# A change to a kernel

A Trainium2 kernel in Tile. Each change is traced through the code before it is run; then its result is given, and at the end why.

## The inputs

From the reference program:

~~~python
D_MODEL = 2048
BATCH = 1
SEQ = 512
DEPTH = 1
CHUNK = 64
MEM_TOKENS = 256
NORM_EPS = 1e-6
GDN_HEAD_DIM = 128
GDN_WIDTH = D_MODEL // 2
GDN_HEADS = GDN_WIDTH // GDN_HEAD_DIM
GDN_CONV = 4
GDN_COLS = 4 * GDN_WIDTH + 2 * GDN_HEADS
RWKV_HEAD_DIM = 64
RWKV_WIDTH = D_MODEL - GDN_WIDTH
RWKV_HEADS = RWKV_WIDTH // RWKV_HEAD_DIM
RWKV_DECAY_RANK = 64
RWKV_AAA_RANK = 64
RWKV_GATE_RANK = 160
RWKV_GN_EPS = 64e-5
RWKV_COLS = 3 * RWKV_WIDTH + RWKV_DECAY_RANK + RWKV_AAA_RANK + RWKV_GATE_RANK
IN_PROJ_COLS = GDN_COLS + RWKV_COLS
XA_HEADS = 4
XA_HEAD_DIM = D_MODEL // XA_HEADS
D_FF = 4 * D_MODEL
kernel_name = "hybrid_gdn_rwkv7_xattn_block"
~~~

The reference program's inputs, by name, type and shape:

~~~text
x: float32 [1, 512, 2048]
mem: float32 [1, 256, 2048]
norm_mix: float32 [1, 2048]
w_in: float32 [1, 2048, 7472]
gdn_conv_w: float32 [1, 4, 3072]
gdn_A_log: float32 [1, 8]
gdn_dt_bias: float32 [1, 8]
gdn_norm_w: float32 [1, 128]
rwkv_mu: float32 [1, 3360]
rwkv_w0: float32 [1, 1024]
rwkv_w2: float32 [1, 64, 1024]
rwkv_a0: float32 [1, 1024]
rwkv_a2: float32 [1, 64, 1024]
rwkv_g2: float32 [1, 160, 1024]
rwkv_k_k: float32 [1, 1024]
rwkv_k_a: float32 [1, 1024]
rwkv_r_k: float32 [1, 16, 64]
rwkv_ln_w: float32 [1, 1024]
rwkv_ln_b: float32 [1, 1024]
w_out: float32 [1, 2048, 2048]
norm_xattn: float32 [1, 2048]
norm_mem: float32 [1, 2048]
xattn_wq: float32 [1, 2048, 2048]
xattn_wk: float32 [1, 2048, 2048]
xattn_wv: float32 [1, 2048, 2048]
xattn_wo: float32 [1, 2048, 2048]
norm_mlp: float32 [1, 2048]
mlp_w_up: float32 [1, 2048, 8192]
mlp_w_down: float32 [1, 8192, 2048]
norm_final: float32 [2048]
~~~

## The kernel

This version passes the check below. Parts that the changes do not touch are left out, as marked.

~~~python
import math
from contextlib import ExitStack
import numpy as np
import concourse.bass as bass
import concourse.tile as tile
from concourse import mybir
F32 = mybir.dt.float32
F32R = mybir.dt.float32r
AF = mybir.ActivationFunctionType
ALU = mybir.AluOpType
AX = mybir.AxisListType
PSUM = bass.MemoryType.PSUM
DRAM = bass.MemoryType.DRAM
P = 128
T = 512
M = 256
KD = 16
GH = 8
NIN = 59
C = math.exp(-0.5)
CST = {}
# ... lines 22 to 28 stand in the diff
PRM = {}
_off = 0
for _n, _w in (("norm_mix", 16), ("norm_xattn", 16), ("norm_mem", 16), ("norm_mlp", 16),
               ("norm_final", 16), ("mu", 27), ("w0", 8), ("a0", 8), ("kk", 8), ("ka", 8),
               ("rk", 8), ("lnw", 8), ("lnb", 8), ("conv", 96), ("gnw", 1), ("dtb", 1),
# ... lines 34 to 37 left out
def constants():
    c = np.zeros((P, NCST), np.float32)
    def put(name, a):
        o, w = CST[name]
        c[:, o:o + w] = a
    i = np.arange(P)
    put("ident", np.eye(P))
    put("ones", 1.0)
    j = np.arange(64)
    st = (j[:, None] < j[None, :]).astype(np.float32)
    inc = (j[:, None] <= j[None, :]).astype(np.float32)
    put("mA", np.tile(np.concatenate([st, inc], 1), (2, 1)))
    def level(n, s):
        a = np.arange(n)
        blk = a[:, None] // (2 * s) == a[None, :] // (2 * s)
        return (blk & (a[:, None] % (2 * s) >= s) & (a[None, :] % (2 * s) < s)).astype(np.float32)
    put("lv64", np.concatenate([np.tile(level(64, 16 << l), (2, 1)) for l in range(2)], 1))
# ... lines 55 to 62 stand in the diff
    es = ExitStack()
    pc = es.enter_context(tc.tile_pool(name="pc", bufs=1))
    pd = es.enter_context(tc.tile_pool(name="pd", bufs=1, space=DRAM))
    ps = es.enter_context(tc.tile_pool(name="ps", bufs=1, space=PSUM))
    pw = es.enter_context(tc.tile_pool(name="pw", bufs=1))
    pa = es.enter_context(tc.tile_pool(name="pa", bufs=1))
    pq_cm = tc.tile_pool(name="pq", bufs=1)
    pq = pq_cm.__enter__()
    prm = pc.tile([P, NPRM], F32, name="prm")
    nc.sync.dma_start(prm, I["prm"])
    NC0 = 256
    cst0 = pc.tile([P, NC0], F32, name="cst0")
    cst = pq.tile([P, NCST - NC0], F32, name="cst")
    def K(name):
        o, w = CST[name]
        return cst0[:, o:o + w] if o < NC0 else cst[:, o - NC0:o - NC0 + w]
    def col(name, i=0):
        o, w = PRM[name]
        return prm[:, o + i:o + i + 1]
    def cols(name):
# ... lines 83 to 96 stand in the diff
        PE.matmul(o, l, r, start=start, stop=stop)
    def rsq(o, x, scale, eps):
        S.activation(o, x, AF.Ln, bias=eps, scale=scale)
        S.activation(o, o, AF.Exp, scale=-0.5)
    def split(src, hi, lo, gain=None):
        if gain is None:
            S.copy(hi, src)
            V.tensor_tensor(out=lo, in0=src, in1=hi.bitcast(F32), op=ALU.subtract)
        else:
            S.activation(hi, src, AF.Copy, scale=gain)
            V.scalar_tensor_tensor(out=lo, in0=src, scalar=gain, in1=hi.bitcast(F32),
# ... lines 108 to 110 left out
    def wraw():
        wcnt[0] += 1
        return tile_of(pw, [P, 1024], F32, "wraw", f"wraw{wcnt[0]}", NWR)
    def wsplit():
        scnt[0] += 1
        return (tile_of(pw, [P, 1024], F32R, "whi", f"whi_{scnt[0]}", NWS),
                tile_of(pw, [P, 1024], F32R, "wlo", f"wlo_{scnt[0]}", NWS))
    def wload(src):
        raw = wraw()
        nc.sync.dma_start(raw if len(src.shape) == 2 else raw.rearrange("p (a b) -> p a b", b=P), src)
# ... lines 121 to 123 left out
    def gemm(pt, wsrc, nk, hi, lo):
        for h in range(nk // 8):
            wh, wl = wload(wsrc[:, h * 1024:(h + 1) * 1024] if nk > 8 else wsrc)
            for kk in range(8):
                k = h * 8 + kk
                sl = slice(kk * P, (kk + 1) * P)
# ... lines 130 to 132 left out
    clock = dict.fromkeys(("PE", "DVE", "ACT", "POOL", "SP"), 0.0)
    landed, seen, slot, holder, turns = {}, {}, {}, {}, {}
    state = {"table": "", "dma": 0.0, "shape": None}
    CROSS = 150.0
    def tile_of(pool, shape, dt, tag, nm, bufs):
        t = pool.tile(shape, dt, tag=tag, name=nm, bufs=bufs)
        turns[tag] = turns.get(tag, -1) + 1
        slot[t.tensor.name] = (tag, turns[tag] % bufs)
        holder[tag, turns[tag] % bufs] = t.tensor.name
        return t
# ... lines 143 to 147 left out
    class Lane:
        def __init__(self, eng, key, wait=0.0, margin=0.0):
            self.eng, self.key, self.slack = eng, key, (wait, margin)
        def __getattr__(self, nm):
            def op(*a, **k):
                aps = [x for x in list(a) + [k[n] for n in sorted(k) if n != "out"] if isinstance(x, bass.AP)]
                out = k["out"] if "out" in k else aps.pop(0)
                return self.key, nm, getattr(self.eng, nm), a, k, out, aps, self.slack
            return op
    SL, SM = Lane(nc.sync, "SP", wait=6000.0), Lane(nc.sync, "SP", margin=2500.0)
    DV, AC, GS, TE, SY = (Lane(e, k) for e, k in ((V, "DVE"), (S, "ACT"), (GP, "POOL"), (PE, "PE"), (nc.sync, "SP")))
    def cost(op):
        eng, nm, _, a, k, out, ins, _ = op
        n = out.free_size()
# ... lines 162 to 168 stand in the diff
                return sw + (110 if sh[0] > 64 else 40)
            if sh == (64, 64):
                return sw + (32 if op[5].tensor.name[:2] in ("ri", "gi", "pa", "pv", "pu", "pw", "pk") else 59)
            return sw + (115 if sh[0] < 128 and n == 128 else 2 * max(n * 0.84, 114))
        if eng == "DVE":
            if nm == "memset":
                return 60 + 0.3 * n
            if nm == "tensor_scalar":
                return 210 + 0.45 * n
            if nm == "tensor_tensor_scan":
                return 90 + 2.2 * n
            return 190 + 1.05 * n if nm == "scalar_tensor_tensor" else 154 + 1.05 * n
        if eng == "ACT":
            need = {AF.Tanh: "e", AF.Ln: "l", AF.Exp: "e"}.get(a[2] if len(a) > 2 else None)
            return (140 + 0.885 * n + 80 * sum(isinstance(x, bass.AP) for x in k.values())
                    + (40 if len(a) > 2 else 0) + (1283 if need and need != state["table"] else 0))
        if eng == "POOL":
            return 116 + 0.75 * n if nm == "memset" else 235 + 2.3 * n
        return 100.0
    def start(op):
        eng, out = op[0], where(op[5])
        t = clock[eng]
        for b, log in [(where(i), landed) for i in op[6]] + [(out, landed), (out, seen)]:
            x, by = log.get(b, (0.0, eng))
            if eng == "SP" and by == "DMA" and b == out and log is landed:
                continue
            t = max(t, x + op[7][0] + (0.0 if by == eng else CROSS))
        return t
    def issue(op):
# ... lines 198 to 203 stand in the diff
            size = math.prod(out.shape) * 4
            state["dma"] = max(state["dma"], t + 330) + size / 300
            t, eng = max(state["dma"] + 700, t + 2900) + slack[1], "DMA"
        else:
            t += d
            clock[eng] = t
        if eng == "PE":
            state["shape"] = None if ins[0].dtype == F32R else (ins[0].partition_size(), ins[0].free_size())
        if eng == "ACT" and len(a) > 2 and a[2] in (AF.Tanh, AF.Ln, AF.Exp):
            state["table"] = "l" if a[2] == AF.Ln else "e"
        landed[where(out)] = (t, eng)
        for i in ins:
            b = where(i)
            if seen.get(b, (0.0, 0))[0] < t:
                seen[b] = (t, eng)
    events = set()
    chains = []
    def chain(gen, rank, done=None):
        chains.append([gen, rank, done, None, None])
    def after(*ev):
        return lambda: ev in events
    def run():
        while chains:
            best = None
            for c in list(chains):
                while c[3] is None:
                    if c[4] is not None:
# ... lines 231 to 235 left out
                    except StopIteration:
                        chains.remove(c)
                        if c[2] is not None:
                            events.add(c[2])
# ... lines 240 to 244 left out
                if c[3] is None:
# ... lines 246 to 248 left out
                if best is None or key < best[0]:
                    best = (key, c)
            if best is None:
                assert not chains or any(c[4] is None or c[4]() for c in chains), "stuck"
# ... lines 253 to 256 left out
    def rsq_(o, x, scale, eps, bias=None):
        yield AC.activation(o, x, AF.Ln, bias=eps, scale=scale)
        if bias is None:
# ... lines 260 to 262 left out
    def split_(src, hi, lo, gain=None):
        if gain is None:
            yield AC.copy(hi, src)
            yield DV.tensor_tensor(out=lo, in0=src, in1=hi.bitcast(F32), op=ALU.subtract)
        else:
            yield AC.activation(hi, src, AF.Copy, scale=gain)
            yield DV.scalar_tensor_tensor(out=lo, in0=src, scalar=gain, in1=hi.bitcast(F32),
                                          op0=ALU.mult, op1=ALU.subtract)
    lock = []
# ... lines 272 to 274 left out
        hi, lo = (tile_of(pm, [P, 512], F32R, t, f"{t}_{pt.tensor.name}", 1) for t in ("sumh", "suml"))
        yield from split_(sq, hi, lo)
        yield TE.matmul(pt, which, lo, start=True, stop=False)
        yield TE.matmul(pt, which, hi, start=False, stop=True)
        lock.pop()
    def act_tile(nm, dt=F32R):
# ... lines 281 to 285 left out
    pm_cm = tc.tile_pool(name="pm", bufs=1)
    pm = pm_cm.__enter__()
    cnt = [0]
    def tl(tag, w=512, bufs=1, shape=None):
        cnt[0] += 1
        return tile_of(pm, shape or [P, w], F32, tag, f"{tag}_{cnt[0]}", bufs)
# ... lines 292 to 311 left out
    def rawload(i):
# ... lines 313 to 315 left out
        o = raws[i] if len(wq[i][1].shape) == 2 else raws[i].rearrange("p (a b) -> p a b", b=M)
        return SY.dma_start(o, wq[i][1])
    def loader():
        w = nm = 0
        for i, (kind, _) in enumerate(wq):
            yield lambda: i in raws
            if kind == "w":
                if w in (2, 3):
                    hi, lo = (tile_of(pm, [P, 1024], F32R, t, f"w{t}", 1) for t in ("BK", "AR", "GA", "GB")[2 * w - 4:2 * w - 2])
# ... lines 325 to 329 left out
                if w in piece:
                    yield after("piece", w)
                    yield from split_(raws[i][:, 512:], hi[:, 512:], lo[:, 512:])
                else:
                    yield from split_(raws[i], hi, lo)
# ... lines 335 to 337 left out
            else:
                yield from (memory if kind == "m" else squares)(nm % 4, raws[i])
                nm += 1
# ... lines 341 to 344 left out
    def consts():
        yield lambda: len(xr) == KD
        yield SY.dma_start(cst0, I["cst"][:, 0:NC0])
        yield SY.dma_start(cst, I["cst"][:, NC0:])
        events.add(("consts",))
    def late(i):
        yield lambda: len(xr) == KD and i - 1 in raws
        yield rawload(i)
    def pieces():
        for i in piece:
            halves[i] = hi, lo = wsplit()
            yield from split_(piece[i], hi[:, 0:512], lo[:, 0:512])
            events.add(("piece", i))
    def half(i):
        return lambda: i in halves and (i not in piece or ("piece", i) in events)
    xhi, xlo = [], []
    acc = tl("r")
# ... lines 362 to 368 stand in the diff
            hi, lo = act_tile(f"xhi{k}"), act_tile(f"xlo{k}")
            yield from split_(xr[k], hi, lo, col("norm_mix", k))
            xhi.append(hi)
            xlo.append(lo)
            if k + XA < KD:
                yield xload(k + XA)
    def xsum():
        yield AC.activation(rstd[:, 0:1], b_one, AF.Ln)
        for k in range(KD):
            yield lambda: len(xhi) > k
            if k == 0:
                yield AC.activation(acc, xr[k], AF.Square)
            else:
                sq = short()
                yield AC.activation(sq, xr[k], AF.Square)
                yield DV.tensor_tensor(out=acc, in0=acc, in1=sq, op=ALU.add)
        yield after("consts")
        pt = psb("pss", "scr", 1)
        yield TE.matmul(pt, ones, acc, start=True, stop=True)
        yield from rsq_(rstd, pt, 1.0 / 2048, b_eps6)
    dp = pq.tile([P, 28], F32, name="dp")
    omu, nA = dp[:, 0:27], dp[:, 27:28]
    hw0, ha0, hka, hgnw, hconv = (cols(n) for n in ("w0", "a0", "ka", "gnw", "conv"))
    onesr = pq.tile([P, P], F32R, name="onesr")
    bonesr = pq.tile([P, P], F32R, name="bonesr")
    def derived():
        yield DV.tensor_scalar(out=omu, in0=cols("mu"), scalar1=-1.0, scalar2=1.0, op0=ALU.mult, op1=ALU.add)
        for t in (hw0, ha0, hka, hgnw, hconv):
            yield DV.tensor_scalar(out=t, in0=t, scalar1=0.5, scalar2=None, op0=ALU.mult)
        yield after("consts")
        yield DV.tensor_copy(onesr, ones)
        yield DV.memset(bonesr.bitcast(F32), 0.0)
        for h in (slice(0, 64), slice(64, 128)):
            yield DV.tensor_copy(bonesr[h, h], ones[h, h])
    ybuf = [pm.tile([P, 515], F32, name=f"y{i}") for i in range(NY)]
    yfree = list(range(NY))
    ys = {}
    def evict(n, pt):
        yield after("rstd")
        yield lambda: bool(yfree)
        b = yfree.pop(0)
        yield DV.tensor_tensor(out=ybuf[b][:, 3:515], in0=pt, in1=rstd, op=ALU.mult)
        ys[n] = b
        events.add(("py", n))
    def gemm_(pts, his, los, first, nk=KD, left=None):
        w = len(pts)
        for h in range(nk // 8):
            for j in range(w):
                yield half(first + h * w + j)
            for kk in range(8):
                k = h * 8 + kk
                sl = slice(kk * P, (kk + 1) * P)
# ... lines 421 to 423 left out
                for j, pt in enumerate(pts):
                    wh, wl = halves[first + h * w + j]
                    yield TE.matmul(pt, wh[:, sl], his[k], start=(k == 0), stop=False)
# ... lines 427 to 433 left out
    def projections():
# ... lines 435 to 453 left out
        for i, (n, h) in enumerate(kpo):
# ... lines 455 to 460 left out
            for k in range(8 * h, 8 * h + 8):
                yield lambda: len(mhl) > k
                sl = slice(k % 8 * P, k % 8 * P + P)
                ab = [TE.matmul(pt, wh[:, sl], mhl[k], start=k == 0, stop=k == KD - 1),
                      TE.matmul(pt[:, 0:M], wl[:, sl], mhl[k][:, 0:M], start=False, stop=False)]
# ... lines 466 to 470 left out
            khl.append(t)
            chain(kevict(n, pt, t[:, 0:M], t[:, M:2 * M]), 0)
        for i in range(2 * KD):
            n, g = i // 2, i % 2
            yield after("kp", KD - 2 + i) if i < 2 else after("kq", i - 2)
# ... lines 476 to 478 left out
            for hh, pt in enumerate(pts):
                for d in range(4):
                    k = g * 8 + hh * 4 + d
                    sl = slice((hh * 4 + d) * P, (hh * 4 + d + 1) * P)
                    ab = [TE.matmul(pt, wh[:, sl], khl[k], start=d == 0, stop=d == 3),
                          TE.matmul(pt[:, 0:M], wl[:, sl], khl[k][:, 0:M], start=False, stop=False)]
# ... lines 485 to 487 left out
    def kevict(n, pt, hi, lo):
        if n == 0:
            yield after("mrs")
        else:
            yield after("kp", n - 1)
        u, t, mw = rstd[:, M:2 * M], ybuf[macc[0]][:, 0:M], ybuf[macc[0]][:, M:2 * M]
        yield AC.copy(u, pt[:, M:2 * M])
        yield DV.tensor_tensor(out=t, in0=pt[:, 0:M], in1=u, op=ALU.add)
        yield DV.tensor_tensor(out=t, in0=t, in1=mw, op=ALU.mult)
        yield from split_(t, hi, lo)
        events.add(("kp", n))
        if n == KD - 1:
            yield after("mrs", 1)
            yfree.append(macc[0])
    def qevict(i, pts):
        yield lambda: bool(yfree)
        b = yfree.pop(0)
        for hh, pt in enumerate(pts):
            o = ybuf[b][:, hh * M:(hh + 1) * M]
            yield AC.copy(o, pt[:, 0:M])
            yield DV.tensor_tensor(out=o, in0=o, in1=pt[:, M:2 * M], op=ALU.add)
        events.add(("kq", i))
        yield SY.dma_start(KQd[i // 2][:, i % 2 * 512:i % 2 * 512 + 512], ybuf[b][:, 0:512])
        yfree.append(b)
    def shiftmix(n, mi, o):
        yield after("py", n)
        y = ybuf[ys[n]]
        yield AC.activation(o, y[:, 2:514], AF.Copy, scale=col("mu", mi))
# ... lines 516 to 523 stand in the diff
        R = tl("gE")
        yield DV.memset(R, 0.0)
        rs128 = tl("bon")
        g8 = slice(32, 40)
        b8 = slice(64, 72)
        yield after("rstd")
        yield AC.activation(nA, col("alog"), AF.Exp)
        yield DV.tensor_scalar(out=nA, in0=nA, scalar1=-1.0, scalar2=None, op0=ALU.mult)
        yield DV.memset(rs128[g8, :], 1.0)
# ... lines 533 to 540 stand in the diff
        yield DV.tensor_scalar(out=sg1, in0=sg1, scalar1=0.5, scalar2=0.5, op0=ALU.mult, op1=ALU.add)
        yield from split_(sg1, sgh, sgl)
        events.add(("lowrank",))
        yield from shiftmix(2, 2, y2)
        yield AC.activation(y2[0:32, :], y2[0:32, :], AF.Tanh, scale=0.5)
        yield AC.activation(R[b8, :], y2[b8, :], AF.Tanh, scale=0.5)
        yield DV.tensor_scalar(out=y2[0:32, :], in0=y2[0:32, :], scalar1=0.5, scalar2=0.5,
                               op0=ALU.mult, op1=ALU.add)
        yield AC.copy(sst[0:32, :], y2[0:32, :])
        yield AC.copy(sst[64:96, :], y2[0:32, :])
        yield DV.tensor_tensor(out=y2[0:32, :], in0=y2[0:32, :], in1=sst[0:32, :].bitcast(F32), op=ALU.subtract)
        yield AC.copy(sst[32:64, :], y2[0:32, :])
        x_, e_ = short(t="st"), tl("gkn")
        yield DV.tensor_scalar(out=x_[g8, :], in0=y2[g8, :], scalar1=col("dtb")[g8, :], scalar2=None, op0=ALU.add)
        yield DV.scalar_tensor_tensor(out=e_[g8, :], in0=x_[g8, :], scalar=-1.0, in1=x_[g8, :],
                                      op0=ALU.mult, op1=ALU.min)
        yield AC.activation(e_[g8, :], e_[g8, :], AF.Exp)
        yield AC.activation(e_[g8, :], e_[g8, :], AF.Ln, bias=b_one[g8, :])
        yield DV.scalar_tensor_tensor(out=x_[g8, :], in0=x_[g8, :], scalar=0.0, in1=e_[g8, :],
                                      op0=ALU.max, op1=ALU.add)
        yield DV.tensor_scalar(out=x_[g8, :], in0=x_[g8, :], scalar1=nA[g8, :], scalar2=None, op0=ALU.mult)
        yield DV.tensor_tensor_scan(out=R[g8, :], data0=rs128[g8, :], data1=x_[g8, :], initial=0.0,
                                    op0=ALU.mult, op1=ALU.add)
        R3 = R.rearrange("p (c t) -> p c t", t=P)
        tail = tl("gqn")
        t3 = tail.rearrange("p (c t) -> p c t", t=P)
        yield DV.tensor_tensor(out=t3[g8], in0=R3[g8, :, P - 1:P].broadcast_to([8, 4, P]),
                               in1=R3[g8], op=ALU.subtract)
        yield AC.activation(R[96:104, :], tail[g8, :], AF.Exp)
        yield DV.tensor_scalar(out=R[b8, :], in0=R[b8, :], scalar1=0.5, scalar2=0.5, op0=ALU.mult, op1=ALU.add)
        pt = psb("prt", "scg", 1)
        for c in range(4):
            yield TE.transpose(pt[:, c * P:(c + 1) * P], R[:, c * P:(c + 1) * P], ident)
        yield SY.dma_start(Rd, R[32:96, :])
        yield DV.tensor_copy(RT, pt.rearrange("p (c a b) -> p c a b", a=4, b=32)[:, :, 1:4, 0:8])
    hA, hB = HALF = slice(0, 64), slice(64, 128)
    solving = []
    TAU = [0] * 4 + [1] * 4
    def pairs(*lists):
        for i in range(0, max(map(len, lists)), 2):
            for l in lists:
                yield from l[i:i + 2]
    WTz = pq.tile([P, 7, P], F32, name="WTz")
    BTz = pq.tile([P, 7, P], F32, name="BTz")
    TtG = pq.tile([P, 4, P], F32, name="TtG")
# ... lines 586 to 604 left out
    def inverse_blocks(nm, store, m, tags, temps, ready, out, moved=False):
# ... lines 606 to 628 left out
        for t, b in (("T", Td), ("U", Ud)):
            yield SY.dma_start(views(bg[m, t])[1], b)
        for t, dst in (("T", Tm), ("U", Tt)):
            full = views(bg[m, t])[0]
            n = m // 2
            for z in (0, 1):
                if t == "T" or not moved:
                    yield SM.dma_start(dst[HALF[z]], full[:, z * n:z * n + n, :])
                else:
                    for c in (0, n // 2):
                        yield SM.dma_start(dst[HALF[z ^ (c > 0)], c:c + n // 2, :],
                                           full[:, z * n + c:z * n + c + n // 2, :])
        out += [Tm, Tt]
    def inverse_levels(nm, Tm, Tt, N3, tags, big):
# ... lines 643 to 645 left out
        def prod(a, b, out, l, r):
            return TE.matmul(out[HALF[b]], l[HALF[a]], r[HALF[a]], start=True, stop=True)
        for l in range(2):
            mk = K("lv64")[:, l * 64:(l + 1) * 64].unsqueeze(1).broadcast_to([P, 2, 64])
            xt = tl(tags[0])
            X = v(xt)
            px = [psb(f"{nm}x{l}", "mg"), psb(f"{nm}w{l}", "mg")]
            pr = lambda c, r: prod(r, r ^ c // 2, col64(px[c // 2], c % 2), N3[:, c, r * 64:r * 64 + 64], Tm[:, c, :])
            yield from pairs([pr(*x) for x in L], [pr(*x) for x in H])
            for f in (0, 1):
                yield DV.tensor_tensor(out=X[:, f * 2:f * 2 + 2], in0=v(px[f])[:, 0:2], in1=mk, op=ALU.mult)
            A, B = psb(f"{nm}u{l}", "mg"), psb(f"{nm}t{l}", "mg")
            tx = lambda c, a, b, o, n: prod(a, b, col64(o, n), Tt[:, c, :], X[:, c, :])
            xt_ = lambda c, a, b, o, n: prod(a, b, col64(o, n), X[:, c, :], Tt[:, c, :])
            if l == 0:
                yield from pairs([tx(c, r, r, A, 4 + c) for c, r in L] + [xt_(c, r, r, A, c) for c, r in L + H],
# ... lines 662 to 665 left out
                for a, b, x in ((hA, hB, 64), (hB, hA, 0)):
                    yield AC.copy(big[b, 2:4, x:x + 64], Tt[a, 2:4])
        yield from pairs([p for c in (0, 1) for p in (tx(c, 0, 0, A, c), xt_(c, 1, 1, A, c))],
                         [p for c in (2, 3) for p in (tx(c, 1, 0, B, c - 2), xt_(c, 0, 1, B, c - 2))])
        for f, pt in ((0, A), (2, B)):
            yield DV.tensor_tensor(out=Tm[hA, f:f + 2], in0=Tm[hA, f:f + 2], in1=v(pt)[hA, 0:2], op=ALU.add)
        for f, pt, x in ((0, A, Tt[hB, 0:2]), (2, B, big[hB, 2:4, 64:128])):
            yield DV.tensor_tensor(out=big[hB, f:f + 2, 64:128], in0=x, in1=v(pt)[hB, 0:2], op=ALU.add)
        ys_ = [prod(0, 1, col64(B, 4 + c), N3[:, c, 64:128], Tm[:, c, :]) for c in range(4)]
        us = [xt_(c, c // 2, 0, (A, B)[c // 2], 2 + c % 2) for c in (0, 2, 1, 3)]
        for p in zip(us, ys_):
            yield from p
        Y = xt[:, 256:512]
        yield DV.tensor_copy(Y[hB], B[hB, 256:512])
        for f, pt, x in ((0, A, Tt[hA, 0:2]), (2, B, big[hA, 2:4, 0:64])):
            yield DV.tensor_tensor(out=big[hA, f:f + 2, 0:64], in0=x, in1=v(pt)[hA, 2:4], op=ALU.add)
        for c in range(4):
            yield TE.matmul(col64(A, 4 + c)[hA], Y[hB, c * 64:(c + 1) * 64], big[hB, c, 64:128], start=True, stop=True)
        yield DV.tensor_copy(big[hA, :, 64:128], v(A[:, 256:512])[hA])
# ... lines 685 to 705 stand in the diff
        E2 = tl("E2")
        yield AC.activation(E2, Lg, AF.Exp, scale=-1.0)
        k_ = tl("k")
        yield from shiftmix(base + 1, 4 + 3 * j, k_)
        sq = short()
        yield AC.activation(sq, k_, AF.Square, scale=col("kk", j))
        pn = psb(f"pn{j}")
        yield from sums_(pn, bonesr, sq)
        kp = tl("kp")
        yield DV.tensor_scalar(out=kp, in0=tA, scalar1=-1.0, scalar2=hka[:, j:j + 1], op0=ALU.add, op1=ALU.mult)
        yield DV.scalar_tensor_tensor(out=kp, in0=kp, scalar=1.0, in1=k_, op0=ALU.add, op1=ALU.mult)
        yield from rsq_(sq, pn, 1.0, b_eps6)
        kk = short()
        yield DV.scalar_tensor_tensor(out=kk, in0=k_, scalar=col("kk", j), in1=sq, op0=ALU.mult, op1=ALU.mult)
        r_ = tl("r")
        yield from shiftmix(base, 3 + 3 * j, r_)
        v_ = tl("v")
# ... lines 723 to 729 stand in the diff
        yield DV.scalar_tensor_tensor(out=kE, in0=kk, scalar=0.5, in1=E2, op0=ALU.mult, op1=ALU.mult)
        AR = tl("AR", shape=[P, 8, 2, 64])
        yield DV.scalar_tensor_tensor(out=AR[:, :, 0, :], in0=c3(kk), scalar=-1.0, in1=E1[:, :, 0:64],
                                      op0=ALU.mult, op1=ALU.mult)
        yield DV.tensor_tensor(out=AR[:, :, 1, :], in0=c3(r_), in1=E1[:, :, 1:65], op=ALU.mult)
        for h, a, b in ((hA, 0, 1), (hB, 1, 0)):
            yield DV.scalar_tensor_tensor(out=BK[h, :, a, :], in0=c3(tA)[h], scalar=1.0, in1=c3(kE)[h],
                                          op0=ALU.add, op1=ALU.mult)
            yield DV.tensor_tensor(out=BK[h, :, b, :], in0=c3(kp)[h], in1=c3(E2)[h], op=ALU.mult)
        flat = lambda a: a.rearrange("p a b -> p (a b)")
        G = [tl(f"G{nm}", shape=[P, 8, P]) for nm in "AB"]
        GA, GB = G
        for q in range(2):
            pgs = [psb(f"pg{nm}{j}_{q}") for nm in "AB"]
            for c in range(4):
                for pg, h in zip(pgs[::-1], (hB, hA)):
                    yield TE.matmul(pg[:, c * P:(c + 1) * P], flat(BK[h, q * 4 + c]), flat(AR[h, q * 4 + c]),
                                    start=True, stop=True)
            for pg, g in zip(pgs, G):
                yield DV.tensor_tensor(out=g[:, q * 4:q * 4 + 4, :], in0=pg.rearrange("p (c t) -> p c t", t=P),
                                       in1=K("mA").unsqueeze(1).broadcast_to([P, 4, P]), op=ALU.mult)
        def store(full):
            yield SY.dma_start(full[:, 0:8, :], GA[hA, :, 0:64])
            yield SY.dma_start(full[:, 8:16, :], GB[hB, :, 0:64])
        inv = []
        chain(inverse_blocks(f"ri{j}", store, 16, ("k", "r", "E2"), lambda: (short(), short(240)), lambda: True, inv,
                             True), 1, ("ri", j))
        yield DV.scalar_tensor_tensor(out=kp, in0=r_, scalar=col("rk", j), in1=kp, op0=ALU.mult, op1=ALU.mult)
        pb = psb(f"pb{j}")
        yield from sums_(pb, bonesr, kp)
        if j:
            yield after("end", j - 1)
        bon = tl("bon")
        yield DV.tensor_tensor(out=bon, in0=pb, in1=v_, op=ALU.mult)
        events.add(("bon", j))
        CS = [slice(c * 64, (c + 1) * 64) for c in range(8)]
        L4, H4 = [(h, c) for c in range(4) for h in (0, 1)], [(h, c) for c in range(4, 8) for h in (0, 1)]
        def prod(a, b, out, l, r):
            return TE.matmul(out[HALF[b]], l[HALF[a]], r[HALF[a]], start=True, stop=True)
        Kt = tl("Kt")
        pks = [psb(f"pk{nm}_{j}") for nm in "AB"]
        for c in range(8):
            for h, pk in zip((hB, hA), pks[::-1]):
                yield TE.transpose(pk[:, CS[c]], flat(BK[h, c]), ident[h, h])
        for h, x, y, pk in ((hA, 0, hB, pks[0]), (hB, 64, hA, pks[1])):
            yield AC.copy(BTz[h, :, x:x + 64], c3(pk)[h, 0:7])
            yield AC.copy(Kt[y], pk[y])
        if j:
            yield after("end", j - 1)
        pv = psb(f"pv{j}")
        pat = [psb(f"pat{j}"), psb(f"pau{j}", "scr", 1)]
        tr = lambda h, c: prod(h, h ^ TAU[c], pat[TAU[c]][:, CS[c % 4]], AR[:, c, 0, :], ident[:, HALF[h]])
        vs = [prod(h, 1 - h, pv[:, CS[c]], v_[:, CS[c]], K("cen")) for h, c in L4 + H4]
        yield from pairs([tr(*x) for x in L4], vs)
        yield from (tr(*x) for x in H4)
        UV = tl("BK", shape=[P, 2, 512])
        U, VV = UV[:, 0], UV[:, 1]
        yield AC.copy(VV, pv)
        At = tl("kp")
        for f in (0, 1):
            yield AC.copy(At[:, f * 256:f * 256 + 256], pat[f][:, 0:256])
        pak, pkv = [psb(f"pak{j}"), psb(f"pal{j}", "scr", 1)], psb(f"pkv{j}")
        kv = lambda h, c: prod(1 - h, 1 - h ^ (1 - TAU[c]), pak[1 - TAU[c]][:, CS[c % 4]], G[h][:, c, 0:64], VV[:, CS[c]])
        yield from pairs([kv(*x) for x in H4], [kv(*x) for x in L4] +
                         [prod(1 - h, h, pkv[:, CS[c]], Kt[:, CS[c]], VV[:, CS[c]]) for h, c in (L4 + H4)[:14]])
        AkV = tl("tA")
        for f in (0, 1):
            yield AC.copy(AkV[:, f * 256:f * 256 + 256], pak[1 - f][:, 0:256])
        Qs = tl("Qs")
        yield DV.tensor_tensor(out=c3(Qs)[:, 1:8], in0=c3(pkv)[:, 0:7],
                               in1=lam[:, 0:7].unsqueeze(2).broadcast_to([P, 7, 64]), op=ALU.mult)
# ... lines 801 to 804 left out
        yield after("ri", j)
        Tt = inv[1]
        Tm = inv[0]
        for l in range(2):
            X = c3(tl("k"))
            mk = K("lv64")[:, l * 64:(l + 1) * 64].unsqueeze(1).broadcast_to([P, 4, 64])
            px = [psb(f"ri{j}x{l}"), psb(f"ri{j}w{l}")]
            pr = lambda h, c: prod(h, h ^ TAU[c], px[TAU[c]][:, CS[c % 4]], G[h][:, c, 0:64], Tm[:, c, :])
            yield from pairs([pr(*x) for x in L4], [pr(*x) for x in H4])
            for f in (0, 1):
                yield DV.tensor_tensor(out=X[:, f * 4:f * 4 + 4], in0=c3(px[f])[:, 0:4], in1=mk, op=ALU.mult)
            p2 = psb(f"ri{j}u{l}")
            up = [prod(h ^ TAU[c], h ^ TAU[c], p2[:, CS[c]], X[:, c, :], Tt[:, c, :]) for h, c in L4 + H4]
            if l == 0:
                p1 = [psb(f"ri{j}s{l}", "scr", 1), psb(f"ri{j}t{l}")]
                pr = lambda h, c: prod(h ^ TAU[c], h, p1[TAU[c]][:, CS[c % 4]], Tt[:, c, :], X[:, c, :])
                yield from pairs([pr(*x) for x in L4] + up, [pr(*x) for x in H4])
                for f in (0, 1):
                    c = slice(f * 4, f * 4 + 4)
                    yield DV.tensor_tensor(out=Tm[:, c], in0=Tm[:, c], in1=c3(p1[f])[:, 0:4], op=ALU.add)
            else:
                pov = psb(f"pov{j}")
# ... lines 827 to 833 stand in the diff
        l, r = ([p for x in z for p in pr(*x)] for z in (L4, H4))
        yield from pairs(l[0::2] + l[5::2], r[0::2] + r[1::2])
        for h in (0, 1):
            for f in (0, 1):
                c = slice(f * 4 or 1, f * 4 + 4)
                yield AC.copy(WTz[HALF[h], c.start - 1:c.stop - 1, h * 64:h * 64 + 64],
                              c3(pq_[f])[HALF[h], c.start - f * 4 + 4:8])
        for f in (0, 1):
            yield DV.tensor_copy(U[:, f * 256:f * 256 + 256], pq_[f][:, 0:256])
        if j < 7:
            chain(rwkv(j + 1), 3)
        lgs = tile_of(pm, [P, 3 * P], F32R, "lgs", f"lgs{j}", 1)
        yield AC.copy(lgs[0:96, 0:2 * P], lg[0:96, :])
        yield AC.copy(lgs[96:128, 0:P], lg[96:128, 0:P])
        yield DV.tensor_tensor(out=lgs[:, 2 * P:3 * P], in0=lg[:, 0:P], in1=lgs[:, 0:P].bitcast(F32), op=ALU.subtract)
        yield DV.tensor_tensor(out=lgs[64:96, P:2 * P], in0=lg[64:96, P:2 * P], in1=lgs[64:96, P:2 * P].bitcast(F32),
                               op=ALU.subtract)
        for c in range(7):
            if c > 0:
                p1 = psb(f"rs1_{j}_{c}", "scr", 1)
                yield TE.matmul(p1[:, 0:64], WTz[:, c - 1, :], Qs[:, CS[c]], start=True, stop=True)
                yield DV.tensor_tensor(out=U[:, CS[c]], in0=p1[:, 0:64], in1=U[:, CS[c]], op=ALU.add)
            p3 = psb(f"rs3_{j}_{c}", "scr", 1)
            lm, nx = lam[:, c:c + 1], CS[c + 1]
            if c > 0:
                yield DV.scalar_tensor_tensor(out=Qs[:, nx], in0=Qs[:, CS[c]], scalar=lm, in1=Qs[:, nx],
                                              op0=ALU.mult, op1=ALU.add)
            yield TE.matmul(p3[:, 0:64], BTz[:, c, :], U[:, CS[c]], start=True, stop=True)
            yield DV.scalar_tensor_tensor(out=Qs[:, nx], in0=p3[:, 0:64], scalar=lm, in1=Qs[:, nx],
                                          op0=ALU.mult, op1=ALU.add)
        p1 = psb(f"rs1_{j}_7", "scr", 1)
# ... lines 865 to 878 stand in the diff
        pvr = psb(f"pvr{j}", "scr", 1)
        yield from sums_(pvr, bonesr, sq)
        yield from rsq_(sq, pvr, 1.0 / 64, b_gn)
        pg = psb(f"pgt{j}", "scr", 1)
        gh, gl, gs = lgs[:, 0:P], lgs[:, 2 * P:3 * P], lgs[0:96, P:2 * P]
        for n, (l, r) in enumerate(((gh, sgh), (gh, sgl), (gl, sgh), (gs, sst[0:96]))):
            yield TE.matmul(pg, l, r, start=n == 0, stop=n == 3)
        yield DV.tensor_tensor(out=cen, in0=cen, in1=sq, op=ALU.mult)
        yield AC.activation(cen, cen, AF.Identity, scale=col("lnw", j), bias=col("lnb", j))
        yield DV.tensor_tensor(out=cen, in0=cen, in1=bon, op=ALU.add)
        yield DV.tensor_tensor(out=cen, in0=pg, in1=cen, op=ALU.mult)
        events.add(("end", j))
        yield SL.dma_start(mixd[8 + j], cen)
    def gdn(h):
# ... lines 893 to 895 left out
        def conv(i, s, tag):
            yield after("py", base + i)
# ... lines 898 to 904 left out
            yfree.append(ys.pop(base + i))
# ... lines 906 to 909 left out
        def normed(x, bias, tag, nm):
            sq = gsh()
            yield AC.activation(sq, x, AF.Square)
            pn = psb(f"gn{h}_{nm}", "mg")
            yield from sums_(pn, onesr, sq)
            yield from rsq_(sq, pn, 1.0, b_eps6, bias)
# ... lines 916 to 918 left out
        yield after("rows")
        yield after("zeros")
        E, B = tl("gE"), tl("gqd")
        yield SL.dma_start(E, Rd[h:h + 1, :].broadcast_to([P, T]))
        yield SL.dma_start(B, Rd[32 + h:33 + h, :].broadcast_to([P, T]))
        k_ = yield from conv(0, 1, "gk")
        EG = tl("gEG")
# ... lines 926 to 928 left out
        for c in range(4):
            cs = slice(c * P, (c + 1) * P)
            yield DV.scalar_tensor_tensor(out=E[:, cs], in0=E[:, cs], scalar=RT[:, c, 0, h:h + 1],
                                          in1=K("mbias"), op0=ALU.subtract, op1=ALU.min)
        yield AC.activation(E, E, AF.Exp)
        Es = tl("gEs")
        yield GS.tensor_tensor(out=c3(Es), in0=c3(E), in1=K("sneg").unsqueeze(1).broadcast_to([P, 4, P]), op=ALU.mult)
        kn = yield from normed(k_, None, "gkn", 0)
        kb = tl("gk")
        yield DV.tensor_tensor(out=kb, in0=kn, in1=B, op=ALU.mult)
        pkk = psb(f"pkk{h}", "mg")
        for c in range(4):
            cs = slice(c * P, (c + 1) * P)
            yield TE.matmul(pkk[:, cs], kn[:, cs], kb[:, cs], start=True, stop=True)
        NTm = Es
        yield DV.tensor_tensor(out=NTm, in0=pkk, in1=Es, op=ALU.mult)
# ... lines 945 to 953 left out
        yield DV.tensor_tensor(out=wd, in0=kb, in1=EG, op=ALU.mult)
        yield DV.tensor_tensor(out=qd, in0=qn, in1=EG, op=ALU.mult)
        pqk = psb(f"pqk{h}", "mg")
        for c in range(4):
            cs = slice(c * P, (c + 1) * P)
            yield TE.matmul(pqk[:, cs], kn[:, cs], qn[:, cs], start=True, stop=True)
        Aq = tl("gAq")
        yield DV.tensor_tensor(out=Aq, in0=pqk, in1=E, op=ALU.mult)
        pkt = psb(f"pkt{h}", "mg")
        for c in range(4):
            cs = slice(c * P, (c + 1) * P)
            yield TE.transpose(pkt[:, cs], kn[:, cs], ident)
        kt = tl("gkt")
        yield DV.tensor_tensor(out=c3(kt), in0=c3(pkt), in1=RT[:, :, 2, h:h + 1].broadcast_to([P, 4, P]), op=ALU.mult)
# ... lines 968 to 970 left out
        for c in range(4):
            cs = slice(c * P, (c + 1) * P)
            yield TE.transpose(pvt[:, cs], v_[:, cs], ident)
        vb = tl("gv")
        yield DV.tensor_tensor(out=c3(vb), in0=c3(pvt), in1=RT[:, :, 1, h:h + 1].broadcast_to([P, 4, P]), op=ALU.mult)
# ... lines 976 to 978 left out
        yield AC.activation(zt, z, AF.Tanh, scale=0.5)
        zs = tl("gz")
        yield DV.scalar_tensor_tensor(out=zs, in0=zt, scalar=1.0, in1=z, op0=ALU.add, op1=ALU.mult)
# ... lines 982 to 987 left out
        for c in range(4):
            cs = slice(c * P, (c + 1) * P)
# ... lines 990 to 1008 left out
        po = psb(f"gpo{h}", "scg", 1)
        for c in range(4):
            cs = slice(c * P, (c + 1) * P)
# ... lines 1012 to 1021 left out
        yield DV.tensor_tensor(out=o, in0=o, in1=sq, op=ALU.mult)
        yield DV.scalar_tensor_tensor(out=o, in0=o, scalar=hgnw, in1=zs, op0=ALU.mult, op1=ALU.mult)
# ... lines 1024 to 1082 left out
    ph = es.enter_context(tc.tile_pool(name="ph", bufs=1, reuse_waits="tile"))
    hres = [ph.tile([P, T], F32, tag=f"h{k}", name=f"h{k}", bufs=1) for k in range(16)]
    def btile(nm, dt=F32R):
# ... lines 1086 to 1094 left out
    def put(i, k, src):
        t = comb[i][k]
        S.copy(t[:, HA], src)
        V.tensor_tensor(out=t[:, HB], in0=src, in1=t[:, HA].bitcast(F32), op=ALU.subtract)
    def sub(o, a, b):
        V.tensor_tensor(out=o, in0=a, in1=b, op=ALU.subtract)
# ... lines 1101 to 1114 left out
    def strassen(nm, pool, src, ks, done, used=None, first=False, wide=(), sums=None):
        w = len(ks) * P
        def raw(p_, tag, bufs, i):
            cnt[0] += 1
            r = p_.tile([P, 1024], F32, tag=tag, name=f"{tag}_{cnt[0]}", bufs=bufs)[:, 0:w] \
                if p_ is pw else p_.tile([P, pool[1]], F32, tag=tag, name=f"{tag}_{cnt[0]}", bufs=bufs)[:, 0:w]
# ... lines 1121 to 1148 left out
        def add(o, a, b, op=ALU.add):
            V.tensor_tensor(out=o, in0=a, in1=b, op=op)
# ... lines 1151 to 1262 left out
        for mt, pt in enumerate(banks.pop(n)):
# ... lines 1264 to 1311 left out
    for p in range(8):
        xs = [None, None]
        def used(i):
# ... lines 1315 to 1320 left out
            elif i == T2 and p == 0:
                spread((B21, 6), (B21, 7))
                sqsum.append(ph.tile([P, T], F32, tag="acc", name="acc1", bufs=1))
# ... lines 1324 to 1351 left out
        V.tensor_scalar(out=rcol, in0=rcol, scalar1=512.0 ** -0.5, scalar2=None, op0=ALU.mult)
        V.tensor_scalar(out=nrcol, in0=rcol, scalar1=-1.0, scalar2=None, op0=ALU.mult)
# ... lines 1354 to 1428 left out
        V.tensor_tensor(out=hres[n], in0=hres[n], in1=pt, op=ALU.add)
# ... lines 1430 to 1444 left out
    pu_cm = tc.tile_pool(name="pu", bufs=1, reuse_waits="tile")
    pu = pu_cm.__enter__()
# ... lines 1447 to 1525 left out
        pt = psb("pss3")[:, HA]
        mm(pt, ones, acc[:, half], start=True, stop=False)
        mm(pt, ones, sq, start=False, stop=True)
# ... lines 1529 to 1531 left out
        V.scalar_tensor_tensor(out=h, in0=h, scalar=col("norm_final", n), in1=rstd[:, half],
                               op0=ALU.mult, op1=ALU.mult)
# ... lines 1534 to 1562 left out
def layout(inputs):
# ... lines 1564 to 1587 left out
    def put(name, arr, rows=slice(0, P)):
        o, n = PRM[name]
        prm[rows, o:o + n] = arr
# ... lines 1591 to 1647 left out
~~~

## The check

Each version is built for the chip and then run in the instruction-level simulator with its race detector on. The run must end, and the outputs must be finite and agree with the reference within bounds. A version can fail by a data race, a semaphore race, a deadlock, NaN or inf, wrong values, a read of memory that it has not written, or a refusal by the build. The simulator fills memory that was never written with NaN and refuses most reads of bytes that still belong to an earlier tile. Tile gives a tile its slot at its first write; tiles of one tag take their slots in the order in which the code first writes them, while other ready work may be reordered; a deadlock over slots is found when the kernel is built.

## Change 1, to the kernel above

~~~diff
--- before.py
+++ after.py
@@ -22,7 +22,7 @@
 _off = 0
 for _n, _w in (("ident", 128), ("ones", 128), ("mA", 128),
                ("lv64", 2 * 64), ("cen", 64), ("sneg", 128), ("mbias", 128),
-               ("rst64", 512)):
+               ("rst64", 256)):
     CST[_n] = (_off, _w)
     _off += _w
 NCST = _off
@@ -55,8 +55,9 @@
     put("cen", np.tile(np.eye(64) - 1.0 / 64, (2, 1)))
     put("sneg", -(i[:, None] < i[None, :]).astype(np.float32))
     put("mbias", np.where(i[:, None] <= i[None, :], 1e30, -1e30))
-    put("rst64", np.tile((np.arange(512) % 64 != 0).astype(np.float32), (P, 1)))
+    put("rst64", np.tile((np.arange(256) % 64 != 0).astype(np.float32), (P, 1)))
     return c
+PLAN=[]
 def build(tc, I, out):
     nc = tc.nc
     V, S, GP, PE = nc.vector, nc.scalar, nc.gpsimd, nc.tensor
@@ -83,14 +84,10 @@
         o, w = PRM[name]
         return prm[:, o:o + w]
     ident, ones = K("ident"), K("ones")
-    def cbias(v, nm):
-        t = pc.tile([P, 1], F32, name=f"cb_{nm}")
-        V.memset(t, float(v))
-        return t
-    b_eps6 = cbias(1e-6, "e6")
-    b_gn = cbias(64e-5, "gn")
-    b_one = cbias(1.0, "one")
-    b_lq = cbias(-0.5 * math.log(128.0), "lq")
+    cb = pc.tile([P, 4], F32, name="cb")
+    b_eps6, b_gn, b_one, b_lq = (cb[:, i:i + 1] for i in range(4))
+    for b, v in ((b_eps6, 1e-6), (b_gn, 64e-5), (b_one, 1.0), (b_lq, -0.5 * math.log(128.0))):
+        V.memset(b, float(v))
     def psb(nm, tag="mx", bufs=2):
         return tile_of(ps, [P, 512], F32, tag, nm, bufs)
     def mm(o, l, r, start=True, stop=True):
@@ -162,7 +159,7 @@
         if eng == "PE":
             l = ins[0]
             if l.dtype == F32R:
-                return n * 0.417 + (13.3 if state["shape"] is None else 120.0)
+                return n * (0.417 if l.partition_size() > 64 else 0.215) + (13.3 if state["shape"] is None else 120.0)
             sh = (l.partition_size(), l.free_size())
             sw = 0 if state["shape"] == sh or sh == (128, 128) else 100
             if nm == "transpose":
@@ -198,6 +195,7 @@
         eng, nm, f, a, k, out, ins, slack = op
         t = start(op)
         d = cost(op)
+        PLAN.append((eng, clock[eng], t, d, out.tensor.name))
         f(*a, **k)
         if eng == "SP":
             clock[eng] = t + (620 if any(x.tensor.name[:2] in ("bg", "nd") for x in [out] + ins) else 330)
@@ -362,7 +360,7 @@
     xr = {}
     XA = 8
     def xload(k):
-        xr[k] = tl(("gq", "gk", "gv", "gz", "gkn", "gqn", "gEs", "gEG", "gqd", "gAq", "gkt", "tA", "E2", "k", "kp", "Kt")[k])
+        xr[k] = tl(("gq", "gk", "gv", "gz", "gkn", "gqn", "gEs", "gEG", "gqd", "gAq", "gkt", "Qs", "E2", "k", "kp", "Kt")[k])
         return SY.dma_start(xr[k], I["xT"][:, k, :])
     def xin():
         for k in range(KD):
@@ -516,8 +514,7 @@
         yield DV.scalar_tensor_tensor(out=o, in0=y[:, 3:515], scalar=omu[:, mi:mi + 1],
                                       in1=o, op0=ALU.mult, op1=ALU.add)
         yfree.append(ys.pop(n))
-    wa = pq.tile([P, T], F32, name="wa")
-    sgh, sgl, sst = (pq.tile([P, T], F32R, name=n) for n in ("sgh", "sgl", "sst"))
+    wah, wal, sgh, sgl, sst = (pq.tile([P, T], F32R, name=n) for n in ("wah", "wal", "sgh", "sgl", "sst"))
     RT = pq.tile([P, 4, 3, 8], F32, name="RT")
     Rd = pd.tile([64, T], F32, name="Rd", tag="Rd")
     def rows():
@@ -533,8 +530,10 @@
         for c in range(4):
             yield DV.memset(rs128[g8, c * P:c * P + 1], 0.0)
         yield after("derived")
+        wa = tl("gEs")
         yield from shiftmix(0, 0, wa)
         yield AC.activation(wa[0:64, :], wa[0:64, :], AF.Tanh)
+        yield from split_(wa, wah, wal)
         sg1, y2 = tl("gAq"), tl("gkt")
         yield from shiftmix(1, 1, sg1)
         yield AC.activation(sg1, sg1, AF.Tanh, scale=0.5)
@@ -685,21 +684,29 @@
     def rwkv(j):
         base = 3 + 7 * j
         js = slice(j * P, (j + 1) * P)
-        lw = tl("lw", P)
+        lw = tl("tA")[:, 0:P]
         yield SM.dma_start(lw, I["w2a2"][:, js])
         c3 = lambda a: a.rearrange("p (c t) -> p c t", t=64)
         yield after("lowrank")
         yield after("zeros")
         pW, pA = psb(f"pW{j}"), psb(f"pA{j}")
-        yield TE.matmul(pW, lw[0:64, :], wa[0:64, :], start=True, stop=True)
-        yield TE.matmul(pA, lw[64:128, :], wa[64:128, :], start=True, stop=True)
+        yield lambda: not lock
+        lock.append(j)
+        lwh, lwl = (tile_of(pm, [P, 512], F32R, t, f"{t}_lw{j}", 1)[:, 0:P] for t in ("sumh", "suml"))
+        yield from split_(lw, lwh, lwl)
+        for n, (l, r) in enumerate(((lwh, wah), (lwh, wal), (lwl, wah))):
+            for pt, h in ((pW, slice(0, 64)), (pA, slice(64, 128))):
+                yield TE.matmul(pt, l[h, :], r[h, :], start=n == 0, stop=n == 2)
+        lock.pop()
         tw = short()
         yield AC.activation(tw, pW, AF.Tanh, scale=0.5, bias=hw0[:, j:j + 1])
         tA = tl("tA")
         yield AC.activation(tA, pA, AF.Tanh, scale=0.5, bias=ha0[:, j:j + 1])
         yield DV.tensor_scalar(out=tw, in0=tw, scalar1=-0.5 * C, scalar2=-0.5 * C, op0=ALU.mult, op1=ALU.add)
         Lg = short()
-        yield DV.tensor_tensor_scan(out=Lg, data0=K("rst64"), data1=tw, initial=0.0, op0=ALU.mult, op1=ALU.add)
+        for c in (slice(i * 256, i * 256 + 256) for i in range(2)):
+            yield DV.tensor_tensor_scan(out=Lg[:, c], data0=K("rst64"), data1=tw[:, c], initial=0.0,
+                                        op0=ALU.mult, op1=ALU.add)
         E1 = tl("E1", shape=[P, 8, 65])
         yield DV.memset(E1[:, :, 0:1], 1.0)
         yield AC.activation(E1[:, :, 1:65], c3(Lg), AF.Exp)
@@ -723,7 +730,7 @@
         yield from shiftmix(base + 2, 5 + 3 * j, v_)
         if j:
             yield after("po", j - 1)
-        lam = tl("lam", 8, 2)
+        lam = tl("lam", 8)
         yield DV.tensor_copy(lam.unsqueeze(2), E1[:, :, 64:65])
         BK = tl("BK", shape=[P, 8, 2, 64])
         kE = short()
@@ -827,7 +834,9 @@
                 yield from pairs(up, [prod(1 - h, h, pov[:, CS[c]], VV[:, CS[c]], G[h][:, c, 64:128]) for h, c in L4 + H4])
             yield DV.tensor_tensor(out=Tt, in0=Tt, in1=c3(p2), op=ALU.add)
         ov = tl("Kt")
-        yield AC.copy(ov, pov)
+        SWAP = ((slice(0, P), slice(0, P), slice(0, 256)), (hA, hB, slice(256, 512)), (hB, hA, slice(256, 512)))
+        for o, i, c in SWAP:
+            yield AC.copy(ov[i if c.start else o, c], pov[o, c])
         pq_ = [psb(f"pu{j}"), psb(f"pwt{j}")]
         pr = lambda h, c: (prod(h ^ TAU[c], h, pq_[TAU[c]][:, CS[c % 4]], Tt[:, c, :], AkV[:, CS[c]]),
                            prod(h ^ TAU[c], h, pq_[TAU[c]][:, CS[c % 4 + 4]], At[:, CS[c]], Tt[:, c, :]))
@@ -865,14 +874,16 @@
         yield TE.matmul(p1[:, 0:64], WTz[:, 6, :], Qs[:, CS[7]], start=True, stop=True)
         yield DV.tensor_tensor(out=U[:, CS[7]], in0=p1[:, 0:64], in1=U[:, CS[7]], op=ALU.add)
         po = psb(f"po{j}", "scr", 1)
-        for c in range(7, 0, -1):
-            for a in HALF:
-                yield TE.matmul(po[a, CS[c]], Qs[a, CS[c]], AR[a, c, 1, :], start=c == 7, stop=False)
-        for c in range(8):
-            for a, g in zip(HALF, G):
-                yield TE.matmul(po[a, CS[c]], U[a, CS[c]], g[a, c, 64:128], start=False, stop=c == 7)
+        oq = lambda h, c: TE.matmul(po[HALF[h ^ TAU[c]], CS[c]], Qs[HALF[h], CS[c]], AR[HALF[h], c, 1, :],
+                                    start=c == 7, stop=False)
+        ou = lambda h, c: TE.matmul(po[HALF[h ^ TAU[c]], CS[c]], U[HALF[h], CS[c]], G[h][HALF[h], c, 64:128],
+                                    start=False, stop=c == 7)
+        of = lambda f, *cs: [f(h, c) for c in cs for h in (0, 1)]
+        yield from pairs(of(oq, 7, 6, 5, 4), of(oq, 3, 2, 1) + of(ou, 0))
+        yield from pairs(of(ou, 4, 5, 6, 7), of(ou, 1, 2, 3))
         cen = short(t="st")
-        yield DV.tensor_tensor(out=cen, in0=po, in1=ov, op=ALU.add)
+        for o, i, c in SWAP:
+            yield DV.tensor_tensor(out=cen[o, c], in0=po[i, c], in1=ov[i, c], op=ALU.add)
         events.add(("po", j))
         sq = tl("Qs")
         yield AC.activation(sq, cen, AF.Square)
~~~

### Trace

1. The hunks in order.
- `rst64` narrows from 512 to 256 columns in `CST` and in `constants()`; `cst` shrinks by 1 KiB a partition.
- `PLAN` is a Python list, appended in `issue`; no instruction.
- Four `[P, 1]` bias tiles become columns of one `cb` tile `[P, 4]`.
- `cost` changes for F32R matmuls with at most 64 rows; this alters the emission order of the chains.
- `xr[11]` moves from tag "tA" to tag "Qs".
- `wa` leaves `pq` for tag "gEs" in `pm`; `wah`, `wal` (F32R, 2 KiB each) enter `pq`, written by `split_(wa, wah, wal)`.
- `lw` moves from tag "lw" to tag "tA"; it is split into tags "sumh", "suml" under `lock`; `pW`, `pA` each get three matmuls.
- The scan into `Lg` becomes two halves.
- `lam` goes from 2 slots to 1.
- `ov` is copied with halves swapped in columns 256:512; `po` is written on `HALF[h ^ TAU[c]]` in a new order; `cen` is added in three pieces.

2. Bias and scan. Each `cb` column is written by `V.memset` before any chain runs. The scan halves start at columns 0 and 256, both multiples of 64, where `rst64` is 0, so `initial=0.0` loses no carry. `data0`, `data1` and `out` are all 256 wide. The values match the old scan.

3. Space. `pq`: +4 KiB (`wah`, `wal`), −2 KiB (`wa`), −1 KiB (`cst`) = +1 KiB. `pm` loses tag "lw" (512 B) and one `lam` slot; `pc` loses three small tiles. Net growth is under 1 KiB; the total cannot be formed from the printed lines.

4. Tag "tA", one slot. Order in `rwkv(j)`: DMA into `lw`, `split_` reads it, then `tA = tl("tA")` is written from `pA`, later `AkV = tl("tA")`. Does `tA` wait on something that waits on it? The readers of `lw` are the copy and subtract of `split_`, which precede the matmuls feeding `tA`. Does `lw(j+1)` arrive while `AkV(j)` still has readers to come? `chain(rwkv(j + 1), 3)` stands after the `pq_` products, the last printed readers of `AkV`. `xr[11]` has left the tag, so `lw(0)` meets a free slot.

5. Tag "Qs". `xr[11]` is first written during `xin` (`xload(k + XA)` at k=3) and read by `split_` and the Square in `xsum`. `Qs(0)` follows "lowrank", which follows `after("rstd")` in `rows`; both reads are long emitted.

6. Tag "gEs". `xr[6]` is read before "rstd". `wa` is written after it, and last read by `split_(wa, wah, wal)` before `events.add(("lowrank",))`. `Es` in `gdn` follows `after("rows")`. `shiftmix` writes all 128 partitions of `wa`, so the split reads written bytes. No overlap of lifetimes.

7. The lock. `rwkv` waits for `not lock`, appends, emits split and six matmuls with no wait between, and pops. `sums_` pops at its end; its acquiring lines 272 to 274 are left out. Only columns 0:128 of `lwh`, `lwl` are written and only those are read. `pW` and `pA` are two live "mx" tiles, hence two banks, which row tiles 0 and 64 need. Each has `start` at n=0 alone. The sum hi·hi + hi·lo + lo·hi drops only lo·lo. The operands are `[64,128]` and `[64,512]`, F32R written through F32R tiles; the Trainium skill does not say whether F32R is restricted at row position 64, so this stays a build risk.

8. `lam` with one slot. `lam(j+1)` is written after `after("po", j)`. The last readers of `lam(j)` are the `scalar_tensor_tensor` updates of `Qs` in the `c` loop, emitted before "po". Lines 801 to 804 are left out but precede these. The write waits only on earlier work.

9. Layout of `po` and `ov`. For c=4..7, TAU=1, head h lands on `HALF[1-h]`. SWAP entry `(hA, hB, 256:512)`: `ov[hB] = pov[hA]`, then `cen[hA] = po[hB] + ov[hB]`. `po[hB]` there holds head 0, as does `pov[hA]` (`prod(1 - h, h, ...)`). The third entry mirrors it. The first entry has `c.start` 0 and copies straight. One input is PSUM, one SBUF, on the same partitions.

10. Written-bits of `po`. `pairs` emits oq(0,7) to hB and oq(1,7) to hA first, both with `start`, clearing each half's bits. Every other oq writes a new column range; ou(h,0) overwrites columns 0:64 where bits are clear; the other ou follow their oq and add. The arithmetic is sound. `stop` on ou(h,7) now precedes ou(0,3), ou(1,3); the Trainium skill, "PSUM — Partial Sum Buffer", states the last flag has no effect on hardware.

11. Neighbours on the PE. Written as row tile → output half:
- oq(0,7) row 0→hB; oq(1,7) row 64→hA; oq(0,3) row 0→hA; oq(1,3) row 64→hB; oq(0,6) row 0→hB; oq(1,6) row 64→hA.
Before the change row 0 always wrote hA and row 64 always hB, so the two row tiles never shared a quadrant. Now oq(1,7) and oq(0,3) are adjacent, from different row tiles, into the same bank and quadrants (partitions 0 to 63). The same holds for oq(1,3) then oq(0,6), and at the end for ou(1,7) row 64→hA then ou(0,3) row 0→hA. The same page states that two PE writes from different row tiles of one tiling mode into one bank and quadrant collide, with software to synchronise them; disjoint columns do not help. All sit in one tile, `po`, with queue order between them. Starting and ending in order does not prevent overlap: the Trainium skill, "TensorE: Matmul & The Clock Gate", shows row tiles running concurrently a few nanoseconds apart. No line inserts a wait.

12. Cross-check against the design. Elsewhere the swapped products use two banks, `pat[TAU[c]]`, `px[TAU[c]]`, `pq_[TAU[c]]`, `p1[TAU[c]]`, so each bank half is fed by one row tile; `p2`, `pv`, `pov`, `pkv` are likewise one row tile per half. One passing case mixes them: bank `B` in `inverse_levels` half hB gets row 0 writes from both `xt_(c, 0, 1, B)` and `ys_`, still a single row tile; `A` half hA gets row 64 only in the final matmuls, which follow a DVE copy of `Y`, itself waiting on earlier PE work. The new `po` is the one printed place that breaks the rule back to back.

13. Weighing. Slots, lock, scan and values close. The F32R 64-row matmul, the late matmuls after `stop`, and SBUF space are possible refusals, unsupported by printed lines. The conflict in `po` follows from the printed order on every schedule, first at j=0 between oq(1,7) and oq(0,3). The forecast is a PSUM bank conflict reported as a data race.

Verdict before the run: it fails with a data race (chance of passing: 17 in 100).

### Result

The version failed with a data race.

~~~text
PsumBankConflict: PSUM bank conflict (core 0): PE WRITE(po0_1818) and the earlier PE WRITE(po0_1818) both use PSUM bank 4, partitions 0-31, and nothing orders them: the earlier instruction is PE instruction #883 and engine PE is only synchronized with PE instructions through #875. PSUM collision: two Tensor Engine matmuls from different row tiles (stationary operands at SBUF partitions 64 and 0, tiling mode 64x64) write the same PSUM bank quadrant (partitions 0-63 and 0-63) without ordering. The PE array runs different row tiles of one tiling mode concurrently; on trn2 this is NRT error 1004 (PSUM_COLLISION) at 4 or more fp32 columns per matmul and silently wrong sums at 1-2 columns.
Prior Instruction I-1822 :  PE Matmult out=[dt.float32@po0_1818_set+448:[[512, 64], [1, 64]]] in=[dt.float32@AR_61_886_set+66496:[[1024, 64], [1, 64]], dt.float32@Qs_76_1202_set+33216:[[512, 64], [1, 64]]] start_tensor_calc=True stop_tensor_calc=False tile_size=(64, 64) tile_position=(64, 0) 
Current Instruction I-1823 :  PE Matmult out=[dt.float32@po0_1818_set+192:[[512, 64], [1, 64]]] in=[dt.float32@AR_61_886_set+448:[[1024, 64], [1, 64]], dt.float32@Qs_76_1202_set+192:[[512, 64], [1, 64]]] start_tensor_calc=False stop_tensor_calc=False tile_size=(64, 64) tile_position=(0, 0) 
~~~

## Trying a fix

Step 11 found this. Prior I-1822 is `oq(1, 7)` (row 64, `po` column 448), current I-1823 `oq(0, 3)` (row 0, column 192), both into bank 4, partitions 0-63, PE synchronized only through #875. A repair must put a real wait between the two `TAU` groups.

~~~diff
--- before.py
+++ after.py
@@ -874,14 +874,19 @@
         yield TE.matmul(p1[:, 0:64], WTz[:, 6, :], Qs[:, CS[7]], start=True, stop=True)
         yield DV.tensor_tensor(out=U[:, CS[7]], in0=p1[:, 0:64], in1=U[:, CS[7]], op=ALU.add)
-        po = psb(f"po{j}", "scr", 1)
         oq = lambda h, c: TE.matmul(po[HALF[h ^ TAU[c]], CS[c]], Qs[HALF[h], CS[c]], AR[HALF[h], c, 1, :],
-                                    start=c == 7, stop=False)
+                                    start=c % 4 == 3, stop=False)
         ou = lambda h, c: TE.matmul(po[HALF[h ^ TAU[c]], CS[c]], U[HALF[h], CS[c]], G[h][HALF[h], c, 64:128],
-                                    start=False, stop=c == 7)
+                                    start=False, stop=c % 4 == 3)
         of = lambda f, *cs: [f(h, c) for c in cs for h in (0, 1)]
-        yield from pairs(of(oq, 7, 6, 5, 4), of(oq, 3, 2, 1) + of(ou, 0))
-        yield from pairs(of(ou, 4, 5, 6, 7), of(ou, 1, 2, 3))
+        po = psb(f"po{j}_1", "scr", 1)
+        yield from of(oq, 7, 6, 5, 4)
+        yield from of(ou, 4, 5, 6, 7)
         cen = short(t="st")
-        for o, i, c in SWAP:
+        for o, i, c in SWAP[1:]:
+            yield DV.tensor_tensor(out=cen[o, c], in0=po[i, c], in1=ov[i, c], op=ALU.add)
+        po = psb(f"po{j}_0", "scr", 1)
+        yield from of(oq, 3, 2, 1)
+        yield from of(ou, 0, 1, 2, 3)
+        for o, i, c in SWAP[:1]:
             yield DV.tensor_tensor(out=cen[o, c], in0=po[i, c], in1=ov[i, c], op=ALU.add)
         events.add(("po", j))
~~~

Each `po` tile now has one row tile per half, and the second takes the single "scr" slot only after the Vector adds have read the first. Each half starts once, at c=7 or c=3, so `ou(h, 0)` still overwrites columns with clear bits. No bank is added. The live range of `cen` grows, and wrong values or a later fault hidden by this race remain possible, but the sums recount correctly. Chance of passing: 80 in 100.

The patched version passed the check.

The run confirms that the two groups in separate turns of the "scr" slot pass, though not on a chip. The patch cures the fault: the second `po` waits for the Vector adds that read the first. It keeps the swapped halves but gives up the interleaving of the two `TAU` groups by `pairs`. "must put a real wait" is too strong: separate banks for the groups would also do.

## Why change 1 failed

The rule, stated by the Trainium skill ("PSUM — Partial Sum Buffer") and by the message: matmuls from different row tiles of one tiling mode must not write one bank and quadrant without synchronisation. The passing kernel also used one `po`, but wrote `po[a, ...]` from `Qs[a, ...]`, so each half had one row tile. At 64 fp32 columns, a collision on a chip gives error 1004.

The trace in hindsight. Step 11 decided it.

Step 10 is false in "`stop` on ou(h,7) now precedes ou(0,3), ou(1,3)": the second `pairs` emits c = 4, 1, 5, 2, 6, 3, 7, so ou(h,7) is last. Hence step 11's "ou(1,7) row 64→hA then ou(0,3)" should be ou(1,6) then ou(0,3), and step 13's "late matmuls after `stop`" do not exist.

Steps 7 and 12 rested partly on left-out lines (lock acquisition, `inverse_levels`). The build accepted SBUF space and the F32R 64-row matmuls; that settles nothing about the chip. The patched version showed no second fault.

To carry over. When a change moves the output of a matmul that uses part of the array's rows, or changes the rows that feed it, list for each PSUM bank and quadrant the row tiles that write it. Two row tiles of one tiling mode on one bank and quadrant need separate PSUM tiles, or a wait or an explicit drain between them, even with disjoint columns.
